# A change to a kernel

A Trainium2 kernel in raw Bass. Each change is traced through the code before it is run; then its result is given, and at the end why.

## The inputs

From the reference program:

~~~python
D_MODEL = 1024
BATCH = 1
SEQ = 128
DEPTH = 1
DEC_BATCH = 1
DEC_SEQ = 512
PAST_LEN = 128
GRID_W = 64
HEAD_DIM = 64
N_Q_HEADS = 8
N_KV_HEADS = 2
GQA_GROUP = N_Q_HEADS // N_KV_HEADS
D_ATTN = N_Q_HEADS * HEAD_DIM
D_KV = N_KV_HEADS * HEAD_DIM
RWKV_HEAD = 64
N_RWKV_HEADS = 8
D_RWKV = N_RWKV_HEADS * RWKV_HEAD
DECAY_LORA = 32
AAA_LORA = 32
GATE_LORA = 96
D_RWKV_IN = 3 * D_RWKV + 2 * DECAY_LORA + 2 * AAA_LORA + GATE_LORA
D_IN = D_ATTN + 2 * D_KV + D_RWKV_IN
D_MIX = D_ATTN + D_RWKV
RWKV_SPLITS = [D_RWKV, 2 * D_RWKV, 3 * D_RWKV, 3 * D_RWKV + 2 * DECAY_LORA, 3 * D_RWKV + 2 * DECAY_LORA + 2 * AAA_LORA]
N_GROUPS = 4
EXPERTS_PER_GROUP = 4
N_EXPERTS = N_GROUPS * EXPERTS_PER_GROUP
TOP_K_FINE = 2
D_EXPERT = 512
Q_BLOCK = 128
ROPE_THETA = 10000.0
NORM_EPS = 1e-6
GN_EPS = 64e-5
DECAY_SCALE = 0.6065306597
kernel_name = 'hymba_gqa_rwkv7_hmoe_diffusion_step'
~~~

The reference program's inputs, by name, type and shape:

~~~text
x_prompt: float32 [1, 128, 1024]
x_sample: float32 [1, 512, 1024]
cache_k: float32 [1, 1, 128, 2, 64]
cache_v: float32 [1, 1, 128, 2, 64]
state_rwkv: float32 [1, 1, 2, 8, 64, 64]
c: float32 [1, 1024]
c_ctx: float32 [1024]
w_mod: float32 [1, 1024, 6144]
b_mod: float32 [1, 6144]
norm1_g: float32 [1, 1024]
norm2_g: float32 [1, 1024]
w_in: float32 [1, 1024, 2528]
mu_shift: float32 [1, 2, 1760]
q_norm_g: float32 [1, 64]
k_norm_g: float32 [1, 64]
w0: float32 [1, 2, 512]
w_lora_up: float32 [1, 2, 32, 512]
a0: float32 [1, 2, 512]
a_lora_up: float32 [1, 2, 32, 512]
g_lora_up: float32 [1, 96, 512]
k_k: float32 [1, 512]
k_a: float32 [1, 512]
r_k: float32 [1, 8, 64]
ln_x_g: float32 [1, 512]
ln_x_b: float32 [1, 512]
w_out: float32 [1, 1024, 1024]
router_c: float32 [1, 1024, 4]
router_c_b: float32 [1, 4]
router_f: float32 [1, 1024, 16]
router_f_b: float32 [1, 16]
exp_gate: float32 [1, 16, 1024, 512]
exp_up: float32 [1, 16, 1024, 512]
exp_down: float32 [1, 16, 512, 1024]
~~~

## The kernel

This version passes the check below. Parts that the changes do not touch are left out, as marked.

~~~python
from contextlib import ExitStack
import numpy as np
import concourse.bass as bass
from concourse import mybir
F32 = mybir.dt.float32
I32 = mybir.dt.int32
ACT = mybir.ActivationFunctionType
ALU = mybir.AluOpType
AX = mybir.AxisListType
P = 128
D = 1024
KT = D // P
T_CTX, T_LAT = 128, 512
T = T_CTX + T_LAT
NTT = T // P
# ... lines 16 to 21 left out
D_RWKV = 512
# ... lines 23 to 26 left out
C = 64
NCH = T // C
DS = 0.6065306597
# ... lines 30 to 41 stand in the diff
BIG = 3.0e38
_CONST = {}
def _const_cols():
    at = 0
    for name, n in (("ident", P), ("sel", 2 * P), ("istack", C), ("upto", 2 * P), ("blockones", P),
# ... lines 47 to 60 stand in the diff
    q = np.arange(P)
    half, pos = q // C, q % C
    put("ident", np.eye(P))
# ... lines 64 to 92 left out
    for g in range(4):
        sel[32 * g, 0] = 1
        sel[32 * g + 1, 1] = 1
# ... lines 96 to 108 stand in the diff
        self.eng, self.sem, self.n = eng, sem, 0
    def __call__(self, ins):
        self.n += 1
        ins.then_inc(self.sem, 1)
        self.eng.wait_ge(self.sem, self.n)
def build(nc, x_prompt, x_sample, cache_k, cache_v, state_rwkv, c, c_ctx, w_mod, b_mod, norm1_g, norm2_g, w_in,
# ... lines 115 to 117 left out
    ctx = ExitStack()
    with ctx:
        phase_sems = []
        def sem(name):
            one = nc.alloc_semaphore(name)
            phase_sems.append(one)
            return one
        top = [0]
        arena = ctx.enter_context(nc.sbuf_tensor("arena", [P, 53000], F32))
        ps = ctx.enter_context(nc.psum_tensor("ps", [P, 8, 512], F32))
        def view(at, *shape):
            n = int(np.prod(shape))
            assert at + n <= 53000, (at, n)
            v = arena[:, at:at + n]
            if len(shape) == 1:
                return v
            names = "abcdef"[:len(shape)]
            return v.rearrange("p (%s) -> p %s" % (" ".join(names), " ".join(names)), **dict(zip(names, shape)))
# ... lines 136 to 139 left out
        const = take(NCONST)
        def cst(name, *shape):
            a, n = _CONST[name]
            v = const[:, a:a + n]
            if len(shape) < 2:
                return v
            names = "abcdef"[:len(shape)]
            return v.rearrange("p (%s) -> p %s" % (" ".join(names), " ".join(names)), **dict(zip(names, shape)))
# ... lines 148 to 158 left out
        LORA_AT = top[0]
# ... lines 160 to 165 left out
        pc_all = take(2, NC4, NCH)
        wsel = take(2, NTT)
        slot_f = take(2, NTT)
# ... lines 169 to 175 stand in the diff
        CB = top[0]
        rws = view(CB, NET, T)
        qk = view(CB + NET * T, NTT, D_ATTN + D_KV)
        vv = view(CB + NET * T + NTT * (D_ATTN + D_KV), NTT, D_KV)
        R = CB + NET * T + NTT * D_QKV
# ... lines 181 to 187 stand in the diff
        shift1 = view(at, 2, D); gain1 = view(at + 2 * D, 2, D); at += 4 * D
        ring = view(at, 3, KT, 512); at += 3 * KT * 512
        hT = view(at, KT, T); at += KT * T
# ... lines 191 to 208 left out
        def chunk_of(what):
            kind, j = what
# ... lines 211 to 219 left out
        ld_const, ld_const2, ld_small, ld_ring0, ld_ring1, ld_ring2 = (
            sem(n) for n in ("ld_const", "ld_const2", "ld_small", "ld_ring0", "ld_ring1", "ld_ring2"))
# ... lines 222 to 248 left out
        sq = qn
# ... lines 250 to 274 left out
        with nc.Block() as block:
            @block.sync
            def _(sp):
                for n, (what, slot) in enumerate(order1):
                    src, w = chunk_of(what)
                    if held_by[what]:
                        kind, j = held_by[what]
                        if kind == "mod":
                            sp.wait_ge(modrow_mm, j + 1)
                        elif kind == "qkv":
                            sp.wait_ge(qkv_mm, 2 * NTT)
                        elif kind == "rw":
                            sp.wait_ge(rw_mm, 2 + 4 * ((j + 1) % 4))
                        else:
                            sp.wait_ge(mod2_mm, j + 1)
                    sp.dma_start(ring[:, slot, :, 0:w], src).then_inc(ld_ring[slot], 16)
                    for tt in TOKENS_AFTER.get(n, ()):
# ... lines 292 to 298 stand in the diff
                sp.dma_start(new_cache_v[0, 0].rearrange("s h d -> s (h d)"), vv[:, 0, :]).then_inc(st_cv, 16)
                sp.dma_start(new_cache_k[0, 0].rearrange("s h d -> s (h d)"), qn[:, 0, 512:640]).then_inc(kc_out, 16)
                sp.wait_ge(st_cv, 16)
                sp.wait_ge(kc_out, 16)
            @block.gpsimd
            def _(pool):
# ... lines 305 to 308 left out
                for dst, src in small:
                    pool.dma_start(dst, src, allow_slow_non_contiguous=True).then_inc(ld_small, 16)
                pool.wait_ge(lora_zero, 1)
                for z in range(2):
                    pool.dma_start(lora_w[32 * z:32 * z + 32, z, :], w_lora_up[0, z]).then_inc(ld_small, 16)
                    pool.dma_start(lora_w[64:65, z, :], w0[0, z].unsqueeze(0)).then_inc(ld_small, 16)
# ... lines 315 to 330 left out
            def _(act):
                for i, v in enumerate((c_ctx, c[0])):
                    act.dma_start(cond[:, 0, i, :], v.rearrange("(p k) -> p k", k=KT)).then_inc(ld_cond, 16)
                act.dma_start(const[:, 0:EARLY_CONST], consts[:, 0:EARLY_CONST]).then_inc(ld_const, 16)
# ... lines 335 to 420 left out
            def _(dve):
# ... lines 422 to 426 left out
                def biased(j):
                    dve.wait_ge(mod_cp, j + 1)
                    row = modrow[0:2, j % 2, :]
# ... lines 430 to 439 left out
                def scaled(tt):
                    cc = 0 if tt == 0 else 1
# ... lines 442 to 448 left out
                def shifted(tt):
                    cc = 0 if tt == 0 else 1
# ... lines 451 to 512 left out
                for n, e in enumerate(E_ORDER):
# ... lines 514 to 531 left out
                    for J in ROW_AT.get(n, ()):
# ... lines 533 to 536 left out
                        row = mrow2[0:2, J % 2, :]
# ... lines 538 to 656 left out
        at = CHM + 8 * NC4 * T
# ... lines 658 to 663 left out
        zrow = view(53000 - D, D)
# ... lines 665 to 671 left out
        z_set, z_done = sem("zrow_set"), sem("zero_done")
# ... lines 673 to 703 left out
        STEPS = NCH
# ... lines 705 to 746 left out
        with nc.Block() as block:
            @block.sync
# ... lines 749 to 760 stand in the diff
                    pool.wait_ge(st_row[u], 16 * NMOD2 // 2)
                pool.memset(zrow, 0.0).then_inc(z_set, 1)
            @block.tensor
# ... lines 764 to 908 left out
            def _(act):
# ... lines 910 to 920 left out
                def key_factors(c4):
                    act.wait_ge(siga_ok, 2 * c4 + 2)
                    for z in range(2):
                        act.activation(part(z, K_, c4), part(z, B_, c4), ACT.Identity, bias=ka1v[:, c4:c4 + 1],
                                       scale=kav[:, c4:c4 + 1]).then_inc(kf_ok, 1)
# ... lines 926 to 1091 left out
            def _(pool):
                nc.clear_and_free_semaphores(phase_sems)
# ... lines 1094 to 1173 left out
        with nc.Block() as block:
            @block.sync
            def _(sp):
# ... lines 1177 to 1181 left out
                for s in range(2, STEPS):
# ... lines 1183 to 1186 left out
                    for k, done in enumerate((d1_mm, l5_mm, d2_mm)):
# ... lines 1188 to 1196 left out
                        else:
                            a4 = k if s in (6, 8) else 3
                            to, src, got = (bonus2, bonus_d, ld_bo) if s < 8 else (attnX, attn_d, ld_at)
# ... lines 1200 to 1207 left out
            def _(pool):
                for s in range(STEPS):
                    if s >= 2:
                        pool.wait_ge(y_mm, s - 1)
                    u = UV[s % 2]
                    for z in range(2):
                        for p in range(2):
                            pool.dma_start(rows(u, 1 - z)[:, z, p * NC4:(p + 1) * NC4], rows(vt, p)[:, chunk_at(z, s)]).then_inc(ld_v[s % 2], 16)
                    for z in range(2):
                        if s or z:
                            pool.wait_ge(u_zero, 2 * s + z)
                        pool.memset(rows(u, z)[:, z], 0.0).then_inc(u_zero, 1)
                    if s == 0:
                        pool.wait_ge(u_zero, 2)
                        pool.memset(states[0], 0.0).then_inc(zeroed, 1)
            @block.tensor
            def _(pe):
# ... lines 1225 to 1235 left out
                def inner(s):
# ... lines 1237 to 1240 left out
                    for p in range(2):
                        for j in range(NC4):
                            h = p * NC4 + j
                            for z in range(2):
                                X = (T1 if z == 0 else T2)[g % 2]
# ... lines 1246 to 1357 left out
                for s in range(STEPS):
                    more = s + 1 < STEPS
# ... lines 1360 to 1399 left out
            def _(act):
# ... lines 1401 to 1416 left out
                for s in range(STEPS):
                    more = s + 1 < STEPS
# ... lines 1419 to 1441 left out
            def _(dve):
# ... lines 1443 to 1483 left out
                for s in range(STEPS):
                    more = s + 1 < STEPS
# ... lines 1486 to 1529 left out
        XS = 53000 - NTT * D
        xs2 = view(XS, NTT, D)
        gate2 = view(XS - 2 * D, 2, D)
# ... lines 1533 to 1537 left out
        wg = [view(RING + j * PIECE, KT, FE) for j in (1, 7, 5)]
        wu = [view(RING + j * PIECE, KT, FE) for j in (2, 3, 6)]
        wd = [view(RING + j * PIECE, 4, D) for j in (8, 4, 0)]
# ... lines 1541 to 1547 stand in the diff
            return exp_up[0][bass.ds(e, 1)].squeeze(0).rearrange("(p k) n -> p k n", p=P)
        def down_of(e):
            return exp_down[0][bass.ds(e, 1)].squeeze(0).rearrange("(p k) n -> p k n", p=P)
# ... lines 1551 to 1557 stand in the diff
        for n in range(NE):
            at, to = sum(CAPQ[:n]), sum(CAPQ[:n + 1])
            FIRST_ROUND.append(at // 4)
            LAST_ROUND.append((to - 1) // 4)
            for r in range(at // 4, (to - 1) // 4 + 1):
                lo, hi = max(at, 4 * r), min(to, 4 * r + 4)
                SEGS[r].append((n, lo - 4 * r, lo - at, hi - lo))
# ... lines 1565 to 1571 stand in the diff
        def rows_landed(r):
            return 16 * sum(len(SEGS[i]) for i in range(r % 2, r + 1, 2))
        lv = [LORA_AT]
        def small_view(*shape):
            v = view(lv[0], *shape)
            lv[0] += int(np.prod(shape))
            assert lv[0] <= LORA_AT + 4 * D_RWKV
            return v
# ... lines 1580 to 1584 left out
        route_w, shift_w = view(COND_AT, 2, KT, NG + NE), view(lv[0], 2, KT, NG + NE)
        E12, prod2 = small_view(2, NTT, NE), small_view(2, NTT, NE)
        mod_cols, base, ssq_half = small_view(2, 2, KT), small_view(2, NG + NE), small_view(2)
# ... lines 1588 to 1597 stand in the diff
             "ld_x5", "ld_mods2", "ld_gate2", "bl_ok", "gm_ok", "gsq_ok", "gv_ok",
             "gs_ok", "yn_ok", "yT_mm", "g_mm", "cat_ok", "mix_mm", "x2_ok",
# ... lines 1600 to 1607 left out
        with nc.Block() as block:
            @block.sync
            def _(sp):
                load_wout(sp, 1)
                for tt in range(NTT):
                    src_x = x_prompt[0] if tt == 0 else x_sample[0, (tt - 1) * P:tt * P, :]
                    sp.dma_start(xs2[:, tt, :], src_x).then_inc(ld_x5, 16)
                for a, i in enumerate((2, 1)):
                    for cc in range(2):
                        sp.dma_start(mod_cols[:, a, cc, :], mod_d[cc, D * i:D * (i + 1)].rearrange("(k p) -> p k", p=P),
                                     allow_slow_non_contiguous=True).then_inc(ld_cols, 16)
                for i, dst, done in ((2, gain2, ld_m2), (1, shift2, ld_m2), (3, gate2, ld_g2b)):
                    for cc in range(2):
                        sp.dma_start(dst[:, cc, :], mod_d[cc, D * i:D * (i + 1)].partition_broadcast(P)).then_inc(done, 16)
                sp.dma_start(wu[0], exp_up[0, FIXED[0]].rearrange("(p k) n -> p k n", p=P)).then_inc(ld_u[0], 16)
# ... lines 1623 to 1633 stand in the diff
                for b, (t0, t1) in enumerate(BATCHES):
                    pool.wait_ge(slot_ok, b + 1)
                    for tt in range(t0, t1):
                        for r in range(2):
                            pool.indirect_dma_start(
                                out=xg_d, out_offset=bass.IndirectOffsetOnAxis(ap=slot_i[:, r * NTT + tt:r * NTT + tt + 1], axis=0),
                                in_=h2[tt], in_offset=None).then_inc(scattered[b], 16)
            @block.scalar
            def _(act):
# ... lines 1643 to 1660 left out
                def x2_turned(tt):
                    act.wait_ge(h2T_mm, 2 * tt + 1)
                    act.activation(h2T_of(tt, 0), ps[:, 6, :].rearrange("p (k t) -> p k t", t=P), ACT.Copy).then_inc(h2T_ok, 1)
                    if tt < NTT - 1:
                        act.wait_ge(h2T_mm, 2 * tt + 2)
                        act.activation(h2T_of(tt, 1), ps[:, 7, :].rearrange("p (k t) -> p k t", t=P), ACT.Copy).then_inc(h2T_ok, 1)
# ... lines 1667 to 1673 left out
                def half_squares(tt, half):
# ... lines 1675 to 1678 left out
                    cols = slice(512 * half, 512 * half + 512)
# ... lines 1680 to 1702 left out
            def _(pe):
# ... lines 1704 to 1749 left out
                def route_logits(tt):
                    cc = 0 if tt == 0 else 1
# ... lines 1752 to 1807 left out
            def _(dve):
# ... lines 1809 to 1855 left out
                def residual(tt, halves=(0, 1)):
                    cc = 0 if tt == 0 else 1
# ... lines 1858 to 1861 left out
                    for half in halves:
                        cols = slice(512 * half, 512 * half + 512)
# ... lines 1864 to 1880 left out
                def normed(tt):
                    cc = 0 if tt == 0 else 1
# ... lines 1883 to 1953 left out
                ch(dve.tensor_copy(offs[:, 0], cst("expert_row")))
# ... lines 1955 to 1972 left out
                ch(dve.tensor_tensor(cnt, offs[:, NTT], cst("expert_row"), ALU.subtract))
                ch(dve.scalar_tensor_tensor(key, cnt, 16.0, cst("tie"), ALU.mult, ALU.add))
                ch(dve.tensor_tensor(sq, key.unsqueeze(1).to_broadcast([P, NE, NE]), key.unsqueeze(2).to_broadcast([P, NE, NE]), ALU.is_gt))
                ch(dve.tensor_reduce(rank, sq, AX.X, ALU.add))
                ch(dve.tensor_tensor(sq, rank.unsqueeze(1).to_broadcast([P, NE, NE]),
# ... lines 1978 to 1994 stand in the diff
            if len(SEGS[r]) == 1:
# ... lines 1996 to 2001 stand in the diff
            @block.sync
            def _(sp):
# ... lines 2004 to 2008 left out
                for _, n, k in order:
                    r = LAST_ROUND[n - 3]
                    e = expert_at(sp, n)
                    if k == 0:
                        sp.wait_ge(g6_mm, r + 1)
                        sp.dma_start(wg[n % 3], gate_of(e)).then_inc(ld_g[n % 3], 16)
                    elif k == 1:
# ... lines 2016 to 2022 stand in the diff
                with sp.If(more > 0):
# ... lines 2024 to 2030 stand in the diff
                            sp.wait_ge(o_gm, j + 1)
                            sp.dma_start(wg[OSLOT], gate_of(e)).then_inc(o_gate, 16)
                            sp.wait_ge(o_um, j + 1)
                            sp.dma_start(wu[OSLOT], up_of(e)).then_inc(o_up, 16)
                            sp.wait_ge(o_ym, j + 1)
                            sp.dma_start(wd[OSLOT], down_of(e)).then_inc(o_down, 16)
            @block.tensor
            def _(pe):
                def x_turn(r):
                    pe.wait_ge(ld_xg[r % 2], rows_landed(r))
                    for k in range(KT):
                        mm = pe.transpose(ps[:, XT0 + k // 4, (k % 4) * P:(k % 4 + 1) * P], xg[r % 2][:, k::KT], ident)
                    mm.then_inc(xgT_mm, 1)
                def gate_up(r):
                    pe.wait_ge(xgT_ok, r + 1)
# ... lines 2046 to 2053 left out
                def h_turn(r):
                    pe.wait_ge(hid_ok, r + 1)
                    for k in range(4):
                        mm = pe.transpose(ps[:, HT, k * P:(k + 1) * P], hid[:, k::4], ident)
                    mm.then_inc(hT6_mm, 1)
                def down(r):
                    for n, _, q0, _ in SEGS[r]:
                        if q0 == 0:
# ... lines 2062 to 2075 stand in the diff
                h_turn(0)
                for r in range(1, NR):
                    gate_up(r)
# ... lines 2079 to 2082 left out
                down(NR - 1)
                pe.wait_ge(over_ok, 1)
                more = n_over(pe)
# ... lines 2086 to 2096 stand in the diff
                            pe.wait_ge(o_xo, j + 1)
                            pe.wait_ge(o_gate, j * 16 + 16)
                            for k in range(KT):
                                mm = pe.matmul(ps[:, GA, :], xgT[:, k, :], wg[OSLOT][:, k, :], start=(k == 0), stop=(k == KT - 1))
                            mm.then_inc(o_gm, 1)
                            pe.wait_ge(o_up, j * 16 + 16)
                            for k in range(KT):
                                mm = pe.matmul(ps[:, UP, :], xgT[:, k, :], wu[OSLOT][:, k, :], start=(k == 0), stop=(k == KT - 1))
                            mm.then_inc(o_um, 1)
                            pe.wait_ge(o_hid, j + 1)
                            for k in range(4):
                                mm = pe.transpose(ps[:, HT, k * P:(k + 1) * P], hid[:, k::4], ident)
                            mm.then_inc(o_ht, 1)
                            pe.wait_ge(o_ho, j + 1)
                            pe.wait_ge(o_down, j * 16 + 16)
# ... lines 2112 to 2115 left out
                            mm.then_inc(o_ym, 1)
            @block.scalar
            def _(act):
                def sigmoid(r):
                    act.wait_ge(g6_mm, r + 1)
                    act.activation(sg, ps[:, GA, :], ACT.Sigmoid).then_inc(sg_ok, 1)
                def x_out(r):
                    act.wait_ge(xgT_mm, r + 1)
                    act.activation(xgT, ps[:, XT0:XT0 + 2, :].rearrange("p b (k t) -> p (b k) t", t=P), ACT.Copy).then_inc(xgT_ok, 1)
# ... lines 2125 to 2172 stand in the diff
            def _(dve):
                ch = Chain(dve, dve6)
                def wide(v, n):
# ... lines 2176 to 2193 stand in the diff
                        ch(dve.scalar_tensor_tensor(ntile, over, float(P * j), ntile, ALU.is_gt, ALU.add))
                    ch(dve.tensor_tensor_scan(incl, one16, ntile, 0.0, ALU.mult, ALU.add))
                    ch(dve.tensor_tensor(ovpos, incl, ntile, ALU.subtract))
# ... lines 2197 to 2199 left out
                def overflow_rows(hot):
                    iota = cst("tile_iota")
# ... lines 2202 to 2205 left out
                    ch(dve.tensor_reduce(over_f[:, 1:1 + NOV], late, AX.X, ALU.add))
                    ch(dve.scalar_tensor_tensor(ovsum, ovpos, -float(P), capE, ALU.mult, ALU.add))
                    ch(dve.tensor_tensor(ovsum, ovsum, cst("expert_row"), ALU.add))
# ... lines 2209 to 2231 stand in the diff
                    ch(dve.tensor_scalar(m1f[:, ts], e2[:, ts], 1.0, None, ALU.add))
# ... lines 2233 to 2238 stand in the diff
                    dve.wait_ge(hsg_ok, r + 1)
# ... lines 2240 to 2305 stand in the diff
        'exp_gate', 'exp_up', 'exp_down']
_OUTS = [((1, T_CTX, D), 'float32'), ((1, T_LAT, D), 'float32'), ((1, 1, T_CTX, NKV, HD), 'float32'),
         ((1, 1, T_CTX, NKV, HD), 'float32'), ((1, 1, 2, 8, HD, HD), 'float32')]
# ... lines 2309 to 2325 left out
~~~

## The check

Each version is built for the chip and then run in the instruction-level simulator with its race detector on. The run must end, and the outputs must be finite and agree with the reference within bounds. A version can fail by a data race, a semaphore race, a deadlock, NaN or inf, wrong values, a read of memory that it has not written, or a refusal by the build. The simulator fills memory that was never written with NaN and refuses most reads of bytes that still belong to an earlier tile.

## Change 1, to the kernel above

~~~diff
--- before.py
+++ after.py
@@ -30,12 +30,15 @@
 NG, EPG, NE = 4, 4, 16
 FE = 512
 QROWS = 32
-CAPQ = (4, 3, 5, 2, 2, 4, 2, 2, 4, 3, 3, 3, 3, 4, 2, 2)
+CAPQ = (4, 3, 5, 2, 2, 4, 2, 2, 4, 3, 3, 3, 3, 2, 2, 4)
 FIXED = (1, 0)
-RANK_OF = (14, 15, 0, 8, 9, 1, 10, 11, 2, 4, 5, 6, 7, 3, 12, 13)
+RANK_OF = (14, 15, 0, 8, 9, 1, 10, 11, 2, 4, 5, 6, 7, 12, 13, 3)
 NR = sum(CAPQ) // 4
 NOV = 12
-SPARE_ROW = NE * T
+TR = T + 3 * QROWS
+SPARE_ROW = NE * TR
+PAD_PARTS, PAD_ROWS = 16, TR // 16
+ASIDE = T + TR
 EPS = 1e-6
 GN_EPS = 64e-5
 GRID_W = 64
@@ -47,14 +50,15 @@
                     ("mask_s", 4 * C), ("eye32", 32), ("eye16", 256),
                     ("rope_c", 4 * HD), ("rope_s", 4 * HD), ("nsel", 40), ("bsel", NTT * P),
                     ("ones", P), ("stricttri", P), ("prio", 4), ("tile_iota", NE), ("expert_row", NE),
-                    ("tie", NE), ("rank_of", NE), ("cap_rows", NE), ("out_row", NE)):
+                    ("tie", NE), ("rank_of", NE), ("cap_rows", NE), ("token", NTT),
+                    ("of_last", 4), ("of_first", 4)):
         _CONST[name] = (at, n)
         at += n
     return at
 NCONST = _const_cols()
 EARLY_CONST = 3 * P
 def const_table():
-    out = np.zeros((P, NCONST), np.float32)
+    out = np.zeros((P, NCONST + 3 * PAD_ROWS), np.float32)
     def put(name, value):
         a, n = _CONST[name]
         out[:, a:a + n] = np.asarray(value, np.float32).reshape(P, n)
@@ -96,13 +100,19 @@
     put("sel", sel)
     put("prio", np.broadcast_to(np.array([4, 3, 2, 1]), (P, 4)))
     put("tile_iota", np.broadcast_to(np.arange(NE), (P, NE)))
-    put("expert_row", np.broadcast_to(np.arange(NE) * T, (P, NE)))
+    put("expert_row", np.broadcast_to(np.arange(NE) * TR, (P, NE)))
     put("tie", np.broadcast_to(np.where(np.arange(NE) < 2, 20000 * (np.arange(NE) - 2), NE - 1 - np.arange(NE)), (P, NE)))
     put("rank_of", np.broadcast_to(np.array(RANK_OF), (P, NE)))
     place = np.argsort(np.array(RANK_OF))
     cap = QROWS * np.array(CAPQ)
     put("cap_rows", np.broadcast_to(cap[place], (P, NE)))
-    put("out_row", np.broadcast_to((np.cumsum(cap) - cap)[place], (P, NE)))
+    put("token", np.arange(P)[:, None] + P * np.arange(NTT))
+    first = np.arange(P)[:, None] < QROWS * np.arange(4)
+    put("of_last", ~first)
+    put("of_first", first * (ASIDE + np.arange(P)[:, None]))
+    pads = out[0:PAD_PARTS, NCONST:].reshape(PAD_PARTS * PAD_ROWS, 3)
+    pads[:, 0] = T + np.arange(TR)
+    out[0:PAD_PARTS, NCONST:] = pads.reshape(PAD_PARTS, 3 * PAD_ROWS)
     return out
 class Chain:
     def __init__(self, eng, sem):
@@ -169,7 +179,7 @@
         COND_AT = top[0]
         cond32 = take(KT, 32)
         vcache = take(P)
-        back_i = ctx.enter_context(nc.sbuf_tensor("back_i", [P, 2 * NTT], I32))
+        add_i = ctx.enter_context(nc.sbuf_tensor("add_i", [P, 5], I32))
         slot_i = ctx.enter_context(nc.sbuf_tensor("slot_i", [P, 2 * NTT], I32))
         plan_i = ctx.enter_context(nc.sbuf_tensor("plan_i", [P, 2 * NE], I32))
         over_i = ctx.enter_context(nc.sbuf_tensor("over_i", [P, 1 + 2 * NOV], I32))
@@ -181,7 +191,8 @@
         attn_d = nc.dram_tensor("attn_scratch", (P, NC4 * T), F32, kind="Internal").ap()
         bonus_d = nc.dram_tensor("bonus_scratch", (P, NC4 * T), F32, kind="Internal").ap()
         xg_d = nc.dram_tensor("gathered_tokens", (SPARE_ROW + P, D), F32, kind="Internal").ap()
-        yg_d = nc.dram_tensor("expert_outputs", ((NR + NOV) * P, D), F32, kind="Internal").ap()
+        sums_d = nc.dram_tensor("token_sums", (ASIDE + P, D), F32, kind="Internal").ap()
+        share_d = nc.dram_tensor("row_shares", (NE * TR, 3), F32, kind="Internal").ap()
         mod_d = nc.dram_tensor("mod_scratch", (2, 4 * D), F32, kind="Internal").ap()
         at = R
         xs = view(at, NTT, D); at += NTT * D
@@ -292,7 +303,7 @@
                         src_x = x_prompt[0] if tt == 0 else x_sample[0, (tt - 1) * P:tt * P, :]
                         sp.dma_start(xs[:, tt, :], src_x).then_inc(ld_x[tt], 16)
                     if n == 5:
-                        sp.dma_start(const[:, EARLY_CONST:], consts[:, EARLY_CONST:]).then_inc(ld_const2, 16)
+                        sp.dma_start(const[:, EARLY_CONST:], consts[:, EARLY_CONST:NCONST]).then_inc(ld_const2, 16)
                 sp.wait_ge(shift_ok, NET)
                 sp.wait_ge(kv_ok, NTT)
                 sp.wait_ge(qn_ok, 1)
@@ -749,12 +760,12 @@
             def _(sp):
                 sp.wait_ge(z_set, 1)
                 for e in range(NE):
-                    sp.dma_start(xg_d[e * T:(e + 1) * T, :].rearrange("(b p) n -> p b n", p=P),
+                    sp.dma_start(xg_d[e * TR:e * TR + T, :].rearrange("(b p) n -> p b n", p=P),
                                  zrow.unsqueeze(1).to_broadcast([P, NTT, D])).then_inc(z_done, 16)
+                    sp.dma_start(share_d[e * TR:(e + 1) * TR, :].rearrange("(p r) c -> p (r c)", p=PAD_PARTS),
+                                 consts[0:PAD_PARTS, NCONST:]).then_inc(z_done, 16)
                 sp.dma_start(xg_d[SPARE_ROW:, :], zrow).then_inc(z_done, 16)
-                sp.dma_start(yg_d[NR * P:, :].rearrange("(b p) n -> p b n", p=P),
-                             zrow.unsqueeze(1).to_broadcast([P, NOV, D])).then_inc(z_done, 16)
-                sp.wait_ge(z_done, 16 * (NE + 2))
+                sp.wait_ge(z_done, 16 * (2 * NE + 1))
             @block.gpsimd
             def _(pool):
                 for u in range(2):
@@ -1541,7 +1552,8 @@
         assert CB + HALF + 4 * D <= RING + PIECE and CB + 2 * HALF <= RING + PIECE and RING + 3 * PIECE <= CHM
         assert CHM + 2 * KT * 512 <= RING + 6 * PIECE and CHM + (NCH + 4) * CHUNK + HALF <= RING + 8 * PIECE
         ld_g, ld_u, ld_d = ([sem(f"{n}_{u}") for u in range(3)] for n in ("ld_gate_w", "ld_up_w", "ld_down_w"))
-        ld_xg, y_st = [sem("ld_xg_0"), sem("ld_xg_1")], sem("y_stored")
+        ld_xg, ld_tok = [sem("ld_xg_0"), sem("ld_xg_1")], [sem("ld_token_share_0"), sem("ld_token_share_1")]
+        sums_ok, share_ok, shared, added = sem("sums_begun"), sem("shares_ready"), sem("shares_scattered"), sem("rows_added")
         def gate_of(e):
             return exp_gate[0][bass.ds(e, 1)].squeeze(0).rearrange("(p k) n -> p k n", p=P)
         def up_of(e):
@@ -1551,7 +1563,7 @@
         def expert_at(eng, n):
             return eng.value_load(plan_i[0:1, n:n + 1], min_val=0, max_val=NE - 1)
         def row_at(eng, n):
-            return eng.value_load(plan_i[0:1, NE + n:NE + n + 1], min_val=0, max_val=(NE - 1) * T)
+            return eng.value_load(plan_i[0:1, NE + n:NE + n + 1], min_val=0, max_val=(NE - 1) * TR)
         xg = [view(P, D), view(CB + D, D)]
         SEGS = [[] for _ in range(NR)]
         FIRST_ROUND, LAST_ROUND = [], []
@@ -1565,7 +1577,7 @@
         def load_rows(eng, r):
             for n, c0, q0, nq in SEGS[r]:
                 if n < len(FIXED):
-                    src = xg_d[FIXED[n] * T + QROWS * q0:FIXED[n] * T + QROWS * (q0 + nq), :]
+                    src = xg_d[FIXED[n] * TR + QROWS * q0:FIXED[n] * TR + QROWS * (q0 + nq), :]
                 else:
                     src = xg_d[bass.ds(row_at(eng, n) + QROWS * q0, QROWS * nq), :]
                 eng.dma_start(xg[r % 2][QROWS * c0:QROWS * (c0 + nq)], src).then_inc(ld_xg[r % 2], 16)
@@ -1588,10 +1600,10 @@
         Msum, posn = small_view(NTT, NE), small_view(NTT, NE)
         offs = small_view(NTT + 1, NE)
         cnt, ntile, incl, one16, spare = (small_view(NE) for _ in range(5))
-        key, rank, over, capE, outE, ovsum, ovpos = (small_view(NE) for _ in range(7))
+        key, rank, over, capE, ovsum, ovpos = (small_view(NE) for _ in range(6))
         sq, sq2 = small_view(NE, NE), small_view(NE, NE)
         plan_f, over_f = small_view(2, NE), small_view(1 + 2 * NOV)
-        back_f, limit_f = small_view(2, NTT), small_view(2, NTT)
+        share, got, add_f = small_view(2, NTT, 3), small_view(NR + 1, 3), small_view(2)
         (ld_x5, ld_m2, ld_g2b, bl_ok, gm_ok, gsq_ok, gv_ok,
          gs_ok, yn_ok, yT_mm, g_mm, cat_ok, mix_mm, x2_ok, ss_ok, v2_ok, sd2_ok, h2_ok, h2T_mm, h2T_ok, lg_mm,
          ec_ok, ex_ok, d2_ok, e2_ok, m_ok, rank_mm, slot_ok, table_ok, dve5, act5) = (sem(n) for n in (
@@ -1623,11 +1635,16 @@
                 sp.wait_ge(cat_ok, NTT)
                 sp.dma_start(wg[0], exp_gate[0, FIXED[0]].rearrange("(p k) n -> p k n", p=P)).then_inc(ld_g[0], 16)
                 sp.dma_start(wd[0], exp_down[0, FIXED[0]].rearrange("(p k) n -> p k n", p=P)).then_inc(ld_d[0], 16)
+                for tt in range(NTT - 1):
+                    sp.wait_ge(x2_ok, tt + 1)
+                    sp.dma_start(sums_d[tt * P:(tt + 1) * P, :], xs2[:, tt, :]).then_inc(sums_ok, 16)
                 sp.wait_ge(mix_mm, 2 * NTT - 1)
                 sp.dma_start(wg[1], exp_gate[0, FIXED[1]].rearrange("(p k) n -> p k n", p=P)).then_inc(ld_g[1], 16)
                 sp.wait_ge(mix_mm, 2 * NTT)
                 sp.dma_start(wu[1], exp_up[0, FIXED[1]].rearrange("(p k) n -> p k n", p=P)).then_inc(ld_u[1], 16)
                 sp.dma_start(wd[1], exp_down[0, FIXED[1]].rearrange("(p k) n -> p k n", p=P)).then_inc(ld_d[1], 16)
+                sp.wait_ge(x2_ok, NTT)
+                sp.dma_start(sums_d[(NTT - 1) * P:T, :], xs2[:, NTT - 1, :]).then_inc(sums_ok, 16)
                 sp.wait_ge(ld_g2b, 32)
             @block.gpsimd
             def _(pool):
@@ -1978,17 +1995,18 @@
                                      cst("rank_of").unsqueeze(2).to_broadcast([P, NE, NE]), ALU.is_equal))
                 ch(dve.tensor_tensor(sq, sq, cst("tile_iota").unsqueeze(1).to_broadcast([P, NE, NE]), ALU.mult))
                 ch(dve.tensor_reduce(plan_f[:, 0], sq, AX.X, ALU.add))
-                ch(dve.tensor_scalar(plan_f[:, 1], plan_f[:, 0], float(T), None, ALU.mult))
+                ch(dve.tensor_scalar(plan_f[:, 1], plan_f[:, 0], float(TR), None, ALU.mult))
                 dve.tensor_copy(plan_i[:, :], plan_f.rearrange("p a n -> p (a n)")).then_inc(table_ok, 1)
-        yo, hid, xgT, sg, hidT = view(CB, D), view(CB + 2 * D, FE), view(P + D, KT, P), view(P + 2 * D, FE), view(LORA_AT + 4 * D_RWKV, 4, P)
+        yo, gw = [view(CB, D), view(XS + D, D)], view(XS, D)
+        hid, xgT, sg, hidT = view(CB + 2 * D, FE), view(P + D, KT, P), view(P + 2 * D, FE), view(LORA_AT + 4 * D_RWKV, 4, P)
         assert CB + 2 * D + FE <= RING and P + 2 * D + FE <= _CONST["prio"][0] and lv[0] <= LORA_AT + 4 * D_RWKV
-        (xgT_mm, xgT_ok, g6_mm, u6_mm, sg_ok, hsg_ok, hid_ok, hT6_mm, hT6_ok, y6_mm, yo_a, yo_v) = (sem(n) for n in (
-            "xgT_mm", "xgT_ok", "gate_mm", "up_mm", "sig6_ok", "gsig_ok", "hid_ok", "hidT_mm", "hidT_ok", "down_mm",
-            "yo_act", "yo_dve"))
+        (xgT_mm, xgT_ok, g6_mm, u6_mm, sg_ok, hsg_ok, hid_ok, hT6_mm, hT6_ok, y6_mm) = (sem(n) for n in (
+            "xgT_mm", "xgT_ok", "gate_mm", "up_mm", "sig6_ok", "gsig_ok", "hid_ok", "hidT_mm", "hidT_ok", "down_mm"))
+        yo_ok, tok_ok = sem("yo_ok"), sem("tokens_ok")
         over_ok, dve6 = sem("over_ok"), sem("dve6")
-        (o_rows, o_gate, o_up, o_down, o_xt, o_xo, o_gm, o_um, o_sg, o_hs, o_hid, o_ht, o_ho, o_ym, o_ya, o_yv, o_st) = (sem(n) for n in (
+        (o_rows, o_gate, o_up, o_down, o_xt, o_xo, o_gm, o_um, o_sg, o_hs, o_hid, o_ht, o_ho, o_ym, o_gw, o_yv, o_go, o_st) = (sem(n) for n in (
             "o_rows", "o_gate_w", "o_up_w", "o_down_w", "o_turned", "o_turn_ok", "o_gate_mm", "o_up_mm", "o_sig", "o_gsig", "o_hid",
-            "o_hid_mm", "o_hidT", "o_down_mm", "o_y_act", "o_y_dve", "o_stored"))
+            "o_hid_mm", "o_hidT", "o_down_mm", "o_gate_rows", "o_y", "o_go", "o_added"))
         GA, UP, XT0, HT, Y0 = 0, 1, 2, 4, 5
         OSLOT = NE % 3
         def tiles_of(r):
@@ -1996,6 +2014,8 @@
                 return [(0, P, SEGS[r][0][0])]
             w = 64 if SEGS[r][0][3] == 2 else 32
             return [(QROWS * c, w, n) for n, c0, _, nq in SEGS[r] for c in range(c0, c0 + nq, w // QROWS)]
+        def tok_adds(r):
+            return 16 * sum(len(SEGS[i]) for i in range(r))
         def n_over(eng):
             return eng.value_load(over_i[0:1, 0:1], min_val=0, max_val=NOV)
         with nc.Block() as block:
@@ -2016,7 +2036,7 @@
                         sp.wait_ge(u6_mm, r + 1)
                         sp.dma_start(wu[n % 3], up_of(e)).then_inc(ld_u[n % 3], 16)
                     else:
-                        sp.wait_ge(y6_mm, r + 1)
+                        sp.wait_ge(y6_mm, 2 * r + 2)
                         sp.dma_start(wd[n % 3], down_of(e)).then_inc(ld_d[n % 3], 16)
                 sp.wait_ge(over_ok, 1)
                 more = n_over(sp)
@@ -2024,7 +2044,7 @@
                     held = LAST_ROUND[NE - 3]
                     sp.wait_ge(g6_mm, held + 1)
                     sp.wait_ge(u6_mm, held + 1)
-                    sp.wait_ge(y6_mm, held + 1)
+                    sp.wait_ge(y6_mm, 2 * held + 2)
                     with sp.Fori(0, NOV) as j:
                         with sp.If(j < more):
                             e = sp.value_load(over_i[0:1, bass.ds(j + 1, 1)], min_val=0, max_val=NE - 1)
@@ -2062,14 +2082,13 @@
                             pe.wait_ge(ld_d[n % 3], 16 * (n // 3 + 1))
                     pe.wait_ge(hT6_ok, r + 1)
                     if r:
-                        pe.wait_ge(yo_a, r)
-                        pe.wait_ge(yo_v, r)
+                        pe.wait_ge(yo_ok, 2 * r)
                     for half in range(2):
                         for k in range(4):
                             for c, m, n in tiles_of(r):
                                 mm = pe.matmul(ps[c:c + m, Y0 + half, :], hidT[:, k, c:c + m], wd[n % 3][:, k, half * 512:(half + 1) * 512],
                                                start=(k == 0), stop=(k == 3))
-                    mm.then_inc(y6_mm, 1)
+                        mm.then_inc(y6_mm, 1)
                 x_turn(0)
                 gate_up(0)
                 x_turn(1)
@@ -2086,11 +2105,10 @@
                 with pe.If(more > 0):
                     for one in (o_gm, o_um, o_ym):
                         pe.nop().then_inc(one, 1)
-                    pe.wait_ge(yo_a, NR)
-                    pe.wait_ge(yo_v, NR)
+                    pe.wait_ge(yo_ok, 2 * NR)
                     with pe.Fori(0, NOV) as j:
                         with pe.If(j < more):
-                            pe.wait_ge(o_rows, j * 16 + 16)
+                            pe.wait_ge(o_rows, j * 32 + 32)
                             for k in range(KT):
                                 mm = pe.transpose(ps[:, XT0 + k // 4, (k % 4) * P:(k % 4 + 1) * P], xg[0][:, k::KT], ident)
                             mm.then_inc(o_xt, 1)
@@ -2125,48 +2143,46 @@
                 def h_out(r):
                     act.wait_ge(hT6_mm, r + 1)
                     act.activation(hidT, ps[:, HT, :].rearrange("p (k t) -> p k t", t=P), ACT.Copy).then_inc(hT6_ok, 1)
-                def y_out(r):
-                    act.wait_ge(y6_mm, r + 1)
-                    if r:
-                        act.wait_ge(y_st, 16 * r)
-                    act.activation(yo[:, 0:512], ps[:, Y0, :], ACT.Copy).then_inc(yo_a, 1)
-                    act.wait_ge(yo_a, r + 1)
-                    act.wait_ge(yo_v, r + 1)
-                    act.dma_start(yg_d[r * P:(r + 1) * P, :], yo).then_inc(y_st, 16)
+                def load_tokens(r):
+                    for n, c0, q0, nq in SEGS[r]:
+                        if n < len(FIXED):
+                            src = share_d[FIXED[n] * TR + QROWS * q0:FIXED[n] * TR + QROWS * (q0 + nq), :]
+                        else:
+                            src = share_d[bass.ds(row_at(act, n) + QROWS * q0, QROWS * nq), :]
+                        act.dma_start(got[QROWS * c0:QROWS * (c0 + nq), r], src).then_inc(ld_tok[r % 2], 16)
                 x_out(0)
                 load_rows(act, 2)
                 sigmoid(0)
                 x_out(1)
                 load_rows(act, 3)
                 h_out(0)
+                act.wait_ge(shared, 32 * NTT)
+                load_tokens(0)
+                load_tokens(1)
                 for r in range(1, NR):
                     sigmoid(r)
                     if r + 1 < NR:
                         x_out(r + 1)
                     if r + 3 < NR:
                         load_rows(act, r + 3)
-                    y_out(r - 1)
                     h_out(r)
-                y_out(NR - 1)
-                act.wait_ge(y_st, 16 * NR)
+                    if r + 1 < NR:
+                        load_tokens(r + 1)
                 act.wait_ge(over_ok, 1)
                 more = n_over(act)
                 with act.If(more > 0):
+                    act.wait_ge(yo_ok, 2 * NR)
                     with act.Fori(0, NOV) as j:
                         with act.If(j < more):
-                            row = act.value_load(over_i[0:1, bass.ds(j + 1 + NOV, 1)], min_val=0, max_val=SPARE_ROW)
+                            row = act.value_load(over_i[0:1, bass.ds(j + 1 + NOV, 1)], min_val=0, max_val=SPARE_ROW - P)
                             act.dma_start(xg[0], xg_d[bass.ds(row, P), :]).then_inc(o_rows, 16)
+                            act.dma_start(got[:, NR], share_d[bass.ds(row, P), :]).then_inc(o_rows, 16)
                             act.wait_ge(o_xt, j + 1)
                             act.activation(xgT, ps[:, XT0:XT0 + 2, :].rearrange("p b (k t) -> p (b k) t", t=P), ACT.Copy).then_inc(o_xo, 1)
                             act.wait_ge(o_gm, j + 2)
                             act.activation(sg, ps[:, GA, :], ACT.Sigmoid).then_inc(o_sg, 1)
                             act.wait_ge(o_ht, j + 1)
                             act.activation(hidT, ps[:, HT, :].rearrange("p (k t) -> p k t", t=P), ACT.Copy).then_inc(o_ho, 1)
-                            act.wait_ge(o_ym, j + 2)
-                            act.activation(yo[:, 0:512], ps[:, Y0, :], ACT.Copy).then_inc(o_ya, 1)
-                            act.wait_ge(o_ya, j + 1)
-                            act.wait_ge(o_yv, j + 1)
-                            act.dma_start(yg_d[bass.ds(j * P + NR * P, P), :], yo).then_inc(o_st, 16)
                             act.wait_ge(o_st, j * 16 + 16)
                             act.activation(sg[:, 0:1], sg[:, 0:1], ACT.Copy)
             @block.vector
@@ -2176,18 +2192,11 @@
                     return v.unsqueeze(1).to_broadcast([P, n, v.shape[1]])
                 def tall(v, n):
                     return v.unsqueeze(2).to_broadcast([P, v.shape[1], n])
-                def lookup(dst, by_expert):
-                    ch(dve.tensor_tensor(prod2.rearrange("p r t e -> p (r t) e"), E12.rearrange("p r t e -> p (r t) e"),
-                                         wide(by_expert, 2 * NTT), ALU.mult))
-                    ch(dve.tensor_reduce(dst.rearrange("p r t -> p (r t)"), prod2.rearrange("p r t e -> p (r t) e"), AX.X, ALU.add))
                 def overflow_table():
                     iota = cst("tile_iota")
                     ch(dve.tensor_tensor(sq, tall(rank, NE), wide(iota, NE), ALU.is_equal))
                     ch(dve.tensor_tensor(sq, sq, wide(cst("cap_rows"), NE), ALU.mult))
                     ch(dve.tensor_reduce(capE, sq, AX.X, ALU.add))
-                    ch(dve.tensor_tensor(sq, tall(rank, NE), wide(iota, NE), ALU.is_equal))
-                    ch(dve.tensor_tensor(sq, sq, wide(cst("out_row"), NE), ALU.mult))
-                    ch(dve.tensor_reduce(outE, sq, AX.X, ALU.add))
                     ch(dve.tensor_tensor(over, cnt, capE, ALU.subtract))
                     ch(dve.tensor_scalar(ntile, over, 0.0, None, ALU.is_gt))
                     for j in range(1, NTT):
@@ -2209,23 +2218,9 @@
                     ch(dve.tensor_tensor(late, hot, wide(ovsum, NOV), ALU.mult))
                     ch(dve.tensor_reduce(over_f[:, 1 + NOV:], late, AX.X, ALU.add))
                     ch(dve.scalar_tensor_tensor(over_f[:, 1 + NOV:], iota[:, 0:NOV], float(P), over_f[:, 1 + NOV:], ALU.mult, ALU.add))
-                    ch(dve.tensor_scalar(over_f[:, 1 + NOV:], over_f[:, 1 + NOV:], float(SPARE_ROW), None, ALU.min))
+                    ch(dve.tensor_scalar(over_f[:, 1 + NOV:], over_f[:, 1 + NOV:], float(SPARE_ROW - P), None, ALU.min))
                     ch(dve.tensor_copy(over_f[:, 0:1], incl[:, NE - 1:NE]))
                     dve.tensor_copy(over_i[:, :], over_f).then_inc(over_ok, 1)
-                def result_rows():
-                    ch(dve.tensor_tensor(outE, outE, cst("expert_row"), ALU.subtract))
-                    ch(dve.tensor_tensor(capE, capE, cst("expert_row"), ALU.add))
-                    ch(dve.scalar_tensor_tensor(ovsum, ovpos, float(P), capE, ALU.mult, ALU.subtract))
-                    ch(dve.tensor_scalar(ovsum, ovsum, float(NR * P), None, ALU.add))
-                    ch(dve.tensor_tensor(ovsum, ovsum, outE, ALU.subtract))
-                    lookup(limit_f, capE)
-                    ch(dve.tensor_tensor(limit_f, slot_f, limit_f, ALU.is_ge))
-                    lookup(back_f, ovsum)
-                    ch(dve.tensor_tensor(limit_f, limit_f, back_f, ALU.mult))
-                    lookup(back_f, outE)
-                    ch(dve.tensor_tensor(back_f, back_f, limit_f, ALU.add))
-                    ch(dve.tensor_tensor(back_f, back_f, slot_f, ALU.add))
-                    ch(dve.tensor_copy(back_i[:, :], back_f.rearrange("p r t -> p (r t)")))
                 def weigh(t0, t1):
                     ts = slice(t0, t1)
                     ch(dve.tensor_reduce(gsum[:, ts], expc[:, ts], AX.X, ALU.add))
@@ -2233,6 +2228,26 @@
                     ch(dve.tensor_tensor(m1f[:, ts], m1f[:, ts], gsum[:, ts], ALU.mult))
                     ch(dve.reciprocal(wsel[:, 0, ts], m1f[:, ts]))
                     ch(dve.tensor_tensor(wsel[:, 1, ts], wsel[:, 0, ts], e2[:, ts], ALU.mult))
+                def shares():
+                    ch(dve.memset(share, 0.0))
+                    ch(dve.tensor_copy(share[:, :, :, 0], cst("token").unsqueeze(1).to_broadcast([P, 2, NTT])))
+                    ch(dve.tensor_copy(share[:, :, 0, 1], wsel[:, :, 0]))
+                    dve.tensor_copy(share[:, :, 1:, 2], wsel[:, :, 1:]).then_inc(share_ok, 1)
+                def gate_rows(r):
+                    ch(dve.tensor_scalar(gw, gate2[:, 0, :], got[:, r, 1:2], None, ALU.mult))
+                    ch(dve.scalar_tensor_tensor(gw, gate2[:, 1, :], got[:, r, 2:3], gw, ALU.mult, ALU.add))
+                def tokens(r):
+                    dve.wait_ge(ld_tok[r % 2], rows_landed(r))
+                    if r > 1:
+                        dve.wait_ge(added, tok_adds(r - 1))
+                    b, at = SEGS[r][0][3], 2 * (r % 2)
+                    ch(dve.tensor_copy(add_f[:, 0:1], got[:, r, 0:1]))
+                    if b < 4:
+                        ch(dve.tensor_scalar(add_f[:, 1:2], got[:, r, 0:1], cst("of_last")[:, b:b + 1], cst("of_first")[:, b:b + 1], ALU.mult, ALU.add))
+                        dve.tensor_copy(add_i[:, at:at + 2], add_f).then_inc(tok_ok, 1)
+                    else:
+                        dve.tensor_copy(add_i[:, at:at + 1], add_f[:, 0:1]).then_inc(tok_ok, 1)
+                    gate_rows(r)
                 def hidden(r):
                     dve.wait_ge(sg_ok, r + 1)
                     dve.tensor_tensor(sg, sg, ps[:, GA, :], ALU.mult).then_inc(hsg_ok, 1)
@@ -2240,66 +2255,89 @@
                     dve.wait_ge(u6_mm, r + 1)
                     dve.tensor_tensor(hid, sg, ps[:, UP, :], ALU.mult).then_inc(hid_ok, 1)
                 def y_out(r):
-                    dve.wait_ge(y6_mm, r + 1)
-                    if r:
-                        dve.wait_ge(y_st, 16 * r)
-                    dve.tensor_copy(yo[:, 512:], ps[:, Y0 + 1, :]).then_inc(yo_v, 1)
+                    for half in range(2):
+                        cols = slice(512 * half, 512 * half + 512)
+                        dve.wait_ge(y6_mm, 2 * r + half + 1)
+                        if r > 1:
+                            dve.wait_ge(added, tok_adds(r - 1))
+                        dve.tensor_tensor(yo[r % 2][:, cols], ps[:, Y0 + half, :], gw[:, cols], ALU.mult).then_inc(yo_ok, 1)
+                weigh(0, NTT)
+                shares()
+                dve.wait_ge(sums_ok, 16 * NTT)
                 hidden(0)
                 hot = overflow_table()
                 for r in range(1, NR):
+                    tokens(r - 1)
                     hidden(r)
+                    y_out(r - 1)
                     if r == 1:
                         overflow_rows(hot)
-                    if r == 2:
-                        result_rows()
-                        weigh(0, NTT)
-                    y_out(r - 1)
+                tokens(NR - 1)
                 y_out(NR - 1)
                 dve.wait_ge(over_ok, 1)
                 more = n_over(dve)
                 with dve.If(more > 0):
+                    dve.wait_ge(added, tok_adds(NR))
                     with dve.Fori(0, NOV) as j:
                         with dve.If(j < more):
+                            dve.wait_ge(o_rows, j * 32 + 32)
+                            dve.tensor_copy(add_i[:, 4:5], got[:, NR, 0:1]).then_inc(o_gw, 1)
+                            dve.tensor_scalar(gw, gate2[:, 0, :], got[:, NR, 1:2], None, ALU.mult).then_inc(o_gw, 1)
                             dve.wait_ge(o_sg, j + 1)
                             dve.tensor_tensor(sg, sg, ps[:, GA, :], ALU.mult).then_inc(o_hs, 1)
+                            dve.wait_ge(o_gw, j * 3 + 2)
+                            dve.scalar_tensor_tensor(gw, gate2[:, 1, :], got[:, NR, 2:3], gw, ALU.mult, ALU.add).then_inc(o_gw, 1)
+                            dve.wait_ge(o_gw, j * 3 + 3)
                             dve.wait_ge(o_hs, j + 1)
                             dve.wait_ge(o_um, j + 2)
                             dve.tensor_tensor(hid, sg, ps[:, UP, :], ALU.mult).then_inc(o_hid, 1)
                             dve.wait_ge(o_ym, j + 2)
-                            dve.tensor_copy(yo[:, 512:], ps[:, Y0 + 1, :]).then_inc(o_yv, 1)
-        yA, yB = view(CB, NTT, D), view(CB + NTT * D, NTT, D)
-        got, y7, st7, dve7 = [sem(f"gathered_{tt}") for tt in range(NTT)], sem("y7"), sem("st7"), sem("dve7")
-        first7 = sem("first7")
-        with nc.Block() as block:
+                            dve.tensor_tensor(yo[0][:, 0:512], ps[:, Y0, :], gw[:, 0:512], ALU.mult).then_inc(o_yv, 1)
+                            dve.tensor_tensor(yo[0][:, 512:], ps[:, Y0 + 1, :], gw[:, 512:], ALU.mult).then_inc(o_yv, 1)
             @block.gpsimd
             def _(pool):
+                def add_rows(index, n, u):
+                    return pool.indirect_dma_start(out=sums_d, out_offset=bass.IndirectOffsetOnAxis(ap=add_i[0:n, index:index + 1], axis=0),
+                                                   in_=yo[u][0:n, :], in_offset=None, compute_op=ALU.add)
+                pool.wait_ge(share_ok, 1)
                 for tt in range(NTT):
-                    for r, dst in enumerate((yA, yB)):
+                    for r in range(2):
                         pool.indirect_dma_start(
-                            out=dst[:, tt, :], out_offset=None, in_=yg_d,
-                            in_offset=bass.IndirectOffsetOnAxis(ap=back_i[:, r * NTT + tt:r * NTT + tt + 1], axis=0)).then_inc(got[tt], 16)
-            @block.vector
-            def _(dve):
-                ch = Chain(dve, dve7)
-                for tt in range(NTT):
-                    cc = 0 if tt == 0 else 1
-                    dve.wait_ge(got[tt], 32)
-                    dve.wait_ge(first7, tt + 1)
-                    ch(dve.scalar_tensor_tensor(yA[:, tt, :], yB[:, tt, :], wsel[:, 1, tt:tt + 1], yA[:, tt, :], ALU.mult, ALU.add))
-                    ch(dve.tensor_tensor(yA[:, tt, :], yA[:, tt, :], gate2[:, cc, :], ALU.mult))
-                    dve.tensor_tensor(yA[:, tt, :], yA[:, tt, :], xs2[:, tt, :], ALU.add).then_inc(y7, 1)
+                            out=share_d, out_offset=bass.IndirectOffsetOnAxis(ap=slot_i[:, r * NTT + tt:r * NTT + tt + 1], axis=0),
+                            in_=share[:, r, tt, :], in_offset=None).then_inc(shared, 16)
+                pool.wait_ge(sums_ok, 16 * NTT)
+                for r in range(NR):
+                    pool.wait_ge(tok_ok, r + 1)
+                    pool.wait_ge(yo_ok, 2 * r + 2)
+                    if r:
+                        pool.wait_ge(added, tok_adds(r))
+                    b, at = SEGS[r][0][3], 2 * (r % 2)
+                    add_rows(at, QROWS * b, r % 2).then_inc(added, 16)
+                    if b < 4:
+                        pool.wait_ge(added, tok_adds(r) + 16)
+                        add_rows(at + 1, P, r % 2).then_inc(added, 16)
+                pool.wait_ge(over_ok, 1)
+                more = n_over(pool)
+                with pool.If(more > 0):
+                    pool.wait_ge(added, tok_adds(NR))
+                    pool.memset(spare[:, 1:2], 0.0).then_inc(o_go, 1)
+                    with pool.Fori(0, NOV) as j:
+                        with pool.If(j < more):
+                            pool.wait_ge(o_go, j + 1)
+                            pool.wait_ge(o_yv, j * 2 + 2)
+                            pool.tensor_tensor(spare[:, 0:1], gate2[:, 0, 0:1], gate2[:, 1, 0:1], ALU.add).then_inc(o_go, 1)
+                            add_rows(4, P, 0).then_inc(o_st, 16)
+                pool.wait_ge(added, tok_adds(NR))
+        st7 = sem("st7")
+        with nc.Block() as block:
+            @block.sync
+            def _(sp):
+                sp.dma_start(y_prompt[0], sums_d[0:P, :], max_dma_last_dim=4096).then_inc(st7, 16)
+                sp.dma_start(y_sample[0, 0:2 * P, :], sums_d[P:3 * P, :], max_dma_last_dim=4096).then_inc(st7, 16)
+                sp.wait_ge(st7, 48)
             @block.scalar
             def _(act):
-                for tt in range(NTT):
-                    act.wait_ge(got[tt], 32)
-                    act.activation(yA[:, tt, :], yA[:, tt, :], ACT.Copy, scale=wsel[:, 0, tt:tt + 1]).then_inc(first7, 1)
-            @block.sync
-            def _(sp):
-                for tt in range(NTT):
-                    sp.wait_ge(y7, tt + 1)
-                    dst = y_prompt[0] if tt == 0 else y_sample[0, (tt - 1) * P:tt * P, :]
-                    sp.dma_start(dst, yA[:, tt, :]).then_inc(st7, 16)
-                sp.wait_ge(st7, 16 * NTT)
+                act.dma_start(y_sample[0, 2 * P:, :], sums_d[3 * P:T, :], max_dma_last_dim=4096).then_inc(st7, 16)
 _INS = ['x_prompt', 'x_sample', 'cache_k', 'cache_v', 'state_rwkv', 'c', 'c_ctx', 'w_mod', 'b_mod', 'norm1_g',
         'norm2_g', 'w_in', 'mu_shift', 'q_norm_g', 'k_norm_g', 'w0', 'w_lora_up', 'a0', 'a_lora_up', 'g_lora_up',
         'k_k', 'k_a', 'r_k', 'ln_x_g', 'ln_x_b', 'w_out', 'router_c', 'router_c_b', 'router_f', 'router_f_b',
~~~

### Trace

1. The diff in order.
   - Capacities and ranks are reordered. Expert stride becomes `TR` = 640+96 = 736, `PAD_ROWS` = 46, `ASIDE` = 1376, `SPARE_ROW` = 11776.
   - Constants: `out_row` goes; `token`, `of_last`, `of_first` and 138 pad columns come.
   - `back_i` becomes `add_i` [P,5]; `yg_d` becomes `sums_d` (1504 rows) and `share_d` (11776 x 3).
   - The const load stops at `NCONST`; the zero block fills `share_d`, and `z_done` becomes 16*(2*NE+1).
   - New semaphores; row stride `TR`; small views `share`, `got`, `add_f`.
   - SP stores `xs2` to `sums_d`.
   - `yo` is doubled and `gw` added in the `xs2` area; `y6_mm` counts halves; ACT's y copy is replaced by `load_tokens`.
   - DVE weighs rows; gpsimd scatters shares and accumulates rows; overflow is reworked.
   - The last block copies `sums_d` to the outputs.

2. Rounds. `CAPQ` sums to 48, so NR = 12. Segments: r0 n0(4); r1 n1(3), n2(1); r2 n2(4); r3 n3, n4 (2,2); r4 n5; r5 n6, n7; r6 n8; r7 n9(3), n10(1); r8 n10(2), n11(2); r9 n11(1), n12(3); r10 n13, n14; r11 n15(4). No round has more than two segments, so one add for `b` = 4 and two for `b < 4` match `tok_adds`. `RANK_OF` sends expert 13 to place 12, 14 to 13, 15 to 3, a permutation. `FIXED` = (1,0) agrees with ranks 15 and 14 under `np.argsort`.

3. Pads. `reshape` of a column slice may copy, but the result is assigned back to `out`. 16 x 46 = 736 triples, so row i of each expert starts as (640+i, 0, 0). `z_done`: 16 experts x 2 plus one is 33 DMAs, equal to the wait. The declaration of `consts` is left out; nothing is assumed about it.

4. Are shares written before read? `weigh` and `shares` are chained on DVE, and the last copy raises `share_ok`. gpsimd waits for it and issues ten scatters, 160 on `shared`; ACT waits `32 * NTT` = 160 before `load_tokens(0)`. Both top-two weights get a slot in different experts. Closed by that wait.

5. Does `gw` at `view(XS, D)` destroy tile 0 of `xs2`, or `yo[1]` tile 1? SP stores five tiles, 80 on `sums_ok`. DVE executes `dve.wait_ge(sums_ok, 16 * NTT)` before any `gw` or `yo` write. The increments of `x2_ok` are left out; the waits for tt+1 match a count per tile. The old last block added `xs2` as the residual, so its final content is the right start for `sums_d`.

6. `ld_tok`. For r = 1, `rows_landed(1)` = 32. Could `load_tokens(3)` fill that count early? ACT issues it after `h_out(2)`, which needs `hidden(2)`, which DVE issues after `tokens(1)`. For r = 11 the odd-round sum is 2+2+2+2+2+1 = 11, so 176. No mixing of rounds.

7. Buffers. `tokens(r)` and `y_out(r)` wait `tok_adds(r-1)`, which covers adds through r-2, the last users of the same `yo` and `add_i` slot. r=2 waits 16, r=11 waits for rounds 0 to 9. The next `gate_rows` overwrites `gw` after `y_out` reads it, behind the wait of the chained `add_f` copy in `tokens`; the read-after-write side is chained too. Of the SBUF buffers, `hidden`, which sits between, uses `sg` and `hid` only.

8. PSUM. DVE reads half 0 after `y6_mm` 2r+1 while TensorE writes the next bank, Y0+1. `down(r)` waits `yo_ok` 2r, so both banks have been read through round r-1. The Trainium skill, in PSUM, requires ordering by bank and quadrant; this gives it. SP's `wd` reuse waits 2r+2, the completed second half.

9. Does the pipeline cycle? Iteration r of DVE needs tokens r-1, loaded one ACT iteration earlier, and adds through r-3. gpsimd's round r-3 needs `tokens(r-3)`, `y_out(r-3)` and its own earlier adds. TensorE's `down(r-1)` needs `yo_ok` 2(r-1) from `y_out(r-2)`. At the last round `tokens(11)` needs adds through round 9, whose `y_out` was in iteration 10. All references point backwards. At the start ACT waits for `shared` only after `h_out(0)`, and gpsimd does not depend on ACT for it.

10. Accumulates. The Trainium skill's DMA page says nothing holds the bytes between an accumulate's read and write, and that indices must be unique. Each add waits for the previous: r=1 first waits 16, its second waits 32. Within one expert tokens are distinct, pad rows are 640+i, and the second add sends its first 32*b rows to 1376+p. Every index is below 1504. `add_f` is exact in fp32. An SWDGE accumulate is allowed.

11. Is the destination of an accumulate written? SP writes `sums_d` rows 0 to 639 only. Rows 640 to 1503 are written by nobody before an add, and an accumulate reads its destination. `of_first` sends first-segment rows there in every `b < 4` round, certainly. With NaN in unwritten memory, those rows hold NaN after the add. Do they reach an output? The last block reads `sums_d[0:P]`, `[P:3P]` and `[3P:T]`, all below 640. No compute operand reads the remainder. The added values are finite: `xg_d` pads are zeroed and shares are zero there. Whether the simulator objects to an accumulate's own read is not shown; this remains an open risk.

12. Do loads reach unzeroed `xg_d` rows 640 to 735? Fixed segments end at 160 at most. Overflow reaches beyond 640 only for an expert with over 576 tokens, improbable. The stride keeps even that inside one expert; the clamp is `SPARE_ROW - P`.

13. Overflow. Each j: ACT sends two loads, 32 on `o_rows`; DVE raises `o_gw` three times and `o_yv` twice; the waits j*32+32, j*3+2, j*3+3 and j*2+2 agree. `o_go` starts at 1 and rises once per trip, matching j+1. ACT waits `o_st` before the next trip, protecting `got`, `add_i[:,4]` and `yo[0]`. The main adds are finished by `tok_adds(NR)`.

14. Space and output. Small views grow by 71-36 = 35 floats; the total has left-out lines, and the printed ones reach about 1466 of 2048. The last block has three DMAs on `st7`, wait 48, covering 640 rows. The old reads of `back_i` and `yg_d` are gone.

15. Forecast. Ordering, counts and indices close. The riskiest access is the add into `sums_d` rows from 640 up: it reads unwritten DRAM, and its effect is confined because output copies stop at row `T`. A simulator refusal there would come first if it occurs; otherwise the version is expected to pass.

Verdict before the run: it passes the check (chance of passing: 60 in 100).

### Result

The version passed the check. It also gave the right result on a Trainium2 chip.

## Why change 1 passed

A near version failed with a semaphore race:

~~~text
SemaphoreRace: DVE (I-9270) waits for semaphore $161 ld_token_share >= 16, which can be met by Activation (I-8658) (incremented it to 16) and also by Activation (I-8673) (incremented it to 48): on hardware the wait may pass after either.
~~~

From that version to this one:

~~~diff
--- before.py
+++ after.py
@@ -1553,5 +1553,5 @@
         assert CHM + 2 * KT * 512 <= RING + 6 * PIECE and CHM + (NCH + 4) * CHUNK + HALF <= RING + 8 * PIECE
         ld_g, ld_u, ld_d = ([sem(f"{n}_{u}") for u in range(3)] for n in ("ld_gate_w", "ld_up_w", "ld_down_w"))
-        ld_xg, ld_tok = [sem("ld_xg_0"), sem("ld_xg_1")], sem("ld_token_share")
+        ld_xg, ld_tok = [sem("ld_xg_0"), sem("ld_xg_1")], [sem("ld_token_share_0"), sem("ld_token_share_1")]
         sums_ok, share_ok, shared, added = sem("sums_begun"), sem("shares_ready"), sem("shares_scattered"), sem("rows_added")
         def gate_of(e):
@@ -2150,5 +2150,5 @@
                         else:
                             src = share_d[bass.ds(row_at(act, n) + QROWS * q0, QROWS * nq), :]
-                        act.dma_start(got[QROWS * c0:QROWS * (c0 + nq), r], src).then_inc(ld_tok, 16)
+                        act.dma_start(got[QROWS * c0:QROWS * (c0 + nq), r], src).then_inc(ld_tok[r % 2], 16)
                 x_out(0)
                 load_rows(act, 2)
@@ -2238,5 +2238,5 @@
                     ch(dve.scalar_tensor_tensor(gw, gate2[:, 1, :], got[:, r, 2:3], gw, ALU.mult, ALU.add))
                 def tokens(r):
-                    dve.wait_ge(ld_tok, 16 * sum(len(SEGS[i]) for i in range(r + 1)))
+                    dve.wait_ge(ld_tok[r % 2], rows_landed(r))
                     if r > 1:
                         dve.wait_ge(added, tok_adds(r - 1))
~~~

Round 0 has one segment and round 1 has two. ACT issues `load_tokens(0)` and `load_tokens(1)` back to back, so three token DMAs can be in flight, and `tokens(0)` waits for the first alone.

The near version counted all three on one semaphore. Its `ld_tok` wait for r = 0 was `>= 16`, which fits DVE I-9270. The message says I-8658 meets it at 16 and I-8673 at 48. These are likely round 0's load and the last load of round 1, since 16 + 2*16 = 48.

The deciding rule comes from the message and from the Trainium skill's DMA page. A DMA's engines finish independently, so with a shared count an early completion of a later DMA can fill the wait. The skill calls for one semaphore per in-flight slot. Stale `got` rows on a chip could follow; not run for the near version.

Here `.then_inc(ld_tok[r % 2], 16)` and `dve.wait_ge(ld_tok[r % 2], rows_landed(r))` separate the rounds by parity: round 0 waits 16 on one semaphore, round 1 waits 32 on the other.

Reuse is also closed. `load_tokens(r + 1)` follows `h_out(r)`, which needs `hidden(r)`, and DVE issues that after `tokens(r - 1)`. So an even or odd round's loads start only after the previous wait on that semaphore has passed.

The trace in hindsight. The forecast was right. Step 6 decided it: parity counts, and `load_tokens(3)` held behind `tokens(1)`.

Step 2 is false: "sends expert 13 to place 12"; `RANK_OF` is indexed by place, so place 13 takes rank 12. Its "ranks 15 and 14" for (1,0) should be 14 and 15.

Step 9 is false: "loaded one ACT iteration earlier"; `load_tokens(r-1)` runs in iteration r-2.

Step 12 is false: "over 576 tokens" is 544: capacity 160 plus 3*128. Its bound "160 at most" holds, since the largest capacity is 5 units of 32.

The pass settles step 11's doubt: the simulator accepted adds into unwritten `sums_d` rows. Step 12's "improbable" was a guess; steps 3, 5 and 14 met left-out lines.

To carry over. When a change issues DMA loads for consecutive rounds before the first is consumed, check that no wait for an earlier round shares its semaphore with a later load whose increments are ordered neither after that wait nor after the increments it counts, and trace what holds back the next load on each reused semaphore.
